# A change to a kernel

A Trainium2 kernel in raw Bass. Each change is traced through the code before it is run; then its result is given, and at the end why.

## The inputs

From the reference program:

~~~python
D_MODEL = 1024
BATCH = 1
SEQ = 512
DEPTH = 1
HEAD_DIM = 64
H_NSA = 4
H_DIL = 6
H_SB = 6
DIL_PAIRS = ((128, 1), (512, 4), (2048, 16))
N_DIL_GROUPS = len(DIL_PAIRS)
H_PER_DIL = H_DIL // N_DIL_GROUPS
CMP_LEN = 32
CMP_STRIDE = 16
CMP_HIDDEN = 128
SEL_BLOCK = 64
SEL_TOPK = 16
WIN_NSA = 512
Q_BLOCK = 128
D_FF = 4 * D_MODEL
N_SOFTMAX_HEADS = H_NSA + H_DIL
RMS_EPS = 1e-6
NEG_INF = -1e30
FORCE_BONUS = 1e4
NSA_Q_W = H_NSA * HEAD_DIM
NSA_KV_W = 6 * HEAD_DIM
NSA_GATE_W = 3 * H_NSA
DIL_W = 3 * H_DIL * HEAD_DIM
SB_W = 3 * H_SB * HEAD_DIM
D_PROJ = NSA_Q_W + NSA_KV_W + NSA_GATE_W + DIL_W + SB_W
PROJ_SPLITS = (NSA_Q_W, NSA_Q_W + NSA_KV_W, NSA_Q_W + NSA_KV_W + NSA_GATE_W,
               NSA_Q_W + NSA_KV_W + NSA_GATE_W + DIL_W)
D_CAT = (H_NSA + H_PER_DIL + H_SB) * HEAD_DIM
DEPTH_2 = 2
CHUNK = 64
N_MIXERS = 2
RWKV_HEAD = 64
RWKV_HEADS = D_MODEL // RWKV_HEAD
DECAY_LORA = 64
AAA_LORA = 64
MV_LORA = 32
GATE_LORA = 160
GN_EPS = 64e-5
CONV_WIDTH = 31
def setup_inputs(seed=0):
    out = dict(first_inputs(seed))
    for name, value in second_inputs(seed + 1).items():
        if name != "x":
            out[name + "_2"] = value
    return out
def setup_inputs(seed=0):
    import zlib
    import numpy as np
    out = dict(_drawn_inputs(seed))
    spreads = {}
    factors = {'norm_mix': 3.493,
     'qk_gain_nsa': 8.0,
     'qk_gain_dil': 8.0,
     'cmp_pe': 2.995,
     'mem_norm_g_2': 8.0,
     'norm_xattn_g_2': 8.0,
     'rwkv_w1_2': 3.434,
     'rwkv_w2_2': 3.43,
     'rwkv_ln_g_2': 3.316,
     'rwkv_ln_b_2': 8.0,
     'conv_b_in_2': 7.59,
     'conv_dw_b_2': 4.285,
     'conv_ln_g_2': 2.875,
     'conv_ln_b_2': 8.0,
     'conv_b_out_2': 5.16}
    for name, (base, spread) in spreads.items():
        noise = np.random.default_rng([zlib.crc32(name.encode()), seed]).standard_normal(out[name].shape)
        drawn = base * np.exp(spread * noise) if base else spread * noise
        out[name] = jnp.asarray(drawn.astype(out[name].dtype))
    for name, factor in factors.items():
        out[name] = (out[name] * factor).astype(out[name].dtype)
    return out
~~~

## The kernel

This version passes the check below. Parts that the changes do not touch are left out, as marked.

~~~python
from contextlib import ExitStack
import numpy as np
import concourse.bass as bass
from concourse import mybir
F32 = mybir.dt.float32
F32R = mybir.dt.float32r
ACT = mybir.ActivationFunctionType
ALU = mybir.AluOpType
AX = mybir.AxisListType
P = 128
T = 512
D = 1024
KD = D // P
# ... lines 14 to 43 left out
CONST_SIZES = [("ident", 128), ("blockones", 128), ("negtri", 128), ("m4", 512), ("cum", 129), ("own", 2 * HEAD_TILES - 2 + 64),
               ("fan_scale", 1), ("fan_bias", 1),
               ("dist", 4 * 512), ("dist_cmp", 4 * 32),
               ("fan", HEAD_TILES * P), ("pick", 4 * HEAD_TILES - 2), ("spread", HEAD_TILES * P)]
CST = {}
_at = 0
for _n, _s in CONST_SIZES:
    CST[_n] = _at
    _at += _s
N_CONST = _at
N_KEEP = CST["dist"]
class Signal:
    def __init__(self, nc, name):
        self.sem = nc.alloc_semaphore(name)
# ... lines 58 to 62 left out
        self.sem, self.base = signal.sem, signal.base
# ... lines 64 to 75 left out
class Core:
    def __init__(self, nc):
# ... lines 78 to 80 left out
        self.chunk = 0
# ... lines 82 to 107 left out
    def cst(self, name, w):
        return self.consts[:, CST[name]:CST[name] + w]
# ... lines 110 to 118 left out
class Start:
    EPS = [1e-6, 64e-6, 64e-5, 1e-5, 1.0]
    def __init__(self, k, a, hs, st):
# ... lines 122 to 124 left out
        self.vecs, self.consts, self.made = k.marks("vecs_landed", "consts_landed", "made")
# ... lines 126 to 129 left out
        self.handed = self.marks[3]
# ... lines 131 to 144 left out
    def scalar(self, act):
# ... lines 146 to 148 left out
        act.dma_start(k.consts[:, :], self.a["consts"][:, 0:N_KEEP]).then_inc(self.consts.sem, 16)
# ... lines 150 to 160 left out
        act.wait_ge(self.consts.sem, self.consts(16))
# ... lines 162 to 194 left out
def open_ring(k, arena, n_chunks):
# ... lines 196 to 199 left out
    k.first, k.limit = k.chunk, k.chunk + n_chunks
# ... lines 201 to 219 left out
class Linear:
    def __init__(self, k, m_tiles, kt, src, act=None, vector=None, pool=None, width=T, feed=None, unroll=False,
# ... lines 222 to 230 left out
        self.marks = k.marks("chunk_used", "bank_free", "weights_hi", "weights_lo", "fed")
# ... lines 232 to 235 left out
        self.chunk, self.c0 = k.chunk, k.chunk - k.first
        self.n_split = min(N, k.limit - k.chunk - AHEAD)
        self.lead = k.lead
        self.n_load = min(N, k.limit - k.chunk - self.lead)
        self.ending = self.n_split < N
        self.raw, self.w, self.slots = k.raw, k.w, k.slots()
        k.chunk += N
# ... lines 243 to 249 left out
        if feed is not None:
            k.advance(kt, "fed")
    def sync(self, sp):
        used, free, hi_r, lo_r, fed = self.marks
        lead = self.lead
        def load(i, j):
# ... lines 256 to 260 left out
            at = self.chunk + j + lead
# ... lines 262 to 270 left out
    def tensor(self, pe):
        k, src, kt, per, width = self.k, self.src, self.kt, self.per, self.width
        used, free, hi_r, lo_r, fed = self.marks
# ... lines 274 to 293 left out
        for i in range(self.n_groups) if by_tile else passes(
# ... lines 295 to 297 left out
            if first_group and self.feed is not None:
                assert per == 1
                for q in range(kt):
                    pe.wait_ge(fed.sem, fed(q + 1))
# ... lines 302 to 350 left out
    def split_hi(self, e, i, n):
        used, free, hi_r, lo_r, fed = self.marks
# ... lines 353 to 357 left out
    def split_lo(self, e, i, n):
        used, free, hi_r, lo_r, fed = self.marks
# ... lines 360 to 380 left out
    def scalar(self, e):
        k, per = self.k, self.per
        used, free, hi_r, lo_r, fed = self.marks
# ... lines 384 to 391 left out
        if self.norm:
# ... lines 393 to 395 left out
            e.activation(k.root[:, :], k.ps[:, 4 - self.bank, :], ACT.Sqrt, scale=1.0 / D, bias=k.bias[1e-6]
# ... lines 397 to 403 left out
    def gpsimd(self, e):
        k, per = self.k, self.per
        used, free, hi_r, lo_r, fed = self.marks
# ... lines 407 to 466 left out
class ClosingTile:
# ... lines 468 to 495 left out
    def sums(self, pe, h):
        product, added, squared, summed, root, inverse, spread = self.closing
# ... lines 498 to 502 left out
    def spreads(self, pe, h):
        k, (product, added, squared, summed, root, inverse, spread) = self.k, self.closing
# ... lines 505 to 507 left out
        mm.then_inc(spread.sem, 1)
# ... lines 509 to 519 left out
    def squares(self, act):
        k, (product, added, squared, summed, root, inverse, spread) = self.k, self.closing
        act.wait_ge(self.last.added.sem, self.last.added(KD - 2))
        for h in range(2):
# ... lines 524 to 526 left out
            act.activation(k.root[:, 2 * h:2 * h + 2], k.ps[:, 4 + 2 * h:6 + 2 * h, 0], ACT.Sqrt, scale=1.0 / D,
# ... lines 528 to 544 left out
    def wait_spread(self, e, h):
        spread = self.closing[6]
        e.wait_ge(spread.sem, spread(h + 1))
# ... lines 548 to 550 left out
def residual(k, kt, src, tmp, per=1, bias=None, squares=True, gain=None, feed=None, early=None, bank=0, ready=None, prev=None,
# ... lines 552 to 610 left out
    stage.handed = lo_r
# ... lines 612 to 621 left out
        self.sp, self.at, self.gw, self.valid = tile("sb_sp", 2, 1280), tile("sb_at", 2, 1280), tile("gates_w", KD, 12), \
# ... lines 623 to 635 left out
        return Linear(self.k, N_PROJ, KD, hs, act=self.in_scalar, vector=self.in_vector, pool=self.in_pool,
                      fill=self.in_tensor, unroll=True, norm=True, ready=ready)
    def wait(self, e, name, n):
        e.wait_ge(self.s[name].sem, self.s[name](n))
    def done(self, ins, name, n=1):
        ins.then_inc(self.s[name].sem, n)
# ... lines 642 to 829 left out
def prepare_mixers(k, a, pr, vt, far, kc, vc):
# ... lines 831 to 833 left out
    tr, te, sq_r, ss_r, rt_r, inv_r, sp_r, nr, picked = k.sig(
        "transposed", "transposed_out", "squared", "heads_summed", "root", "inverse", "spread", "normed", "picks_loaded")
# ... lines 836 to 839 left out
    with k.tile("hn_sq", [P, 4, T], F32) as sq, k.tile("hn_rt", [P, 2, T], F32) as rt, \
# ... lines 841 to 845 left out
        def _(sp):
            c = CST["fan"]
            sp.dma_start(pos[:, :], a["cmp_pe"]).then_inc(placed.sem, 16)
            sp.dma_start(w1[:, :, :], a["cmp_w1"]).then_inc(ld.sem, 16)
            sp.dma_start(far[:, c - N_KEEP:], a["consts"][:, c:CST["pick"]]).then_inc(picked.sem, 16)
            sp.dma_start(w2[:, :], a["cmp_w2"]).then_inc(w2_ld.sem, 16)
            sp.dma_start(far[:, 0:c - N_KEEP], a["consts"][:, N_KEEP:c]).then_inc(k.sig("distances_loaded").sem, 16)
        @block.tensor
        def _(pe):
# ... lines 855 to 861 left out
            for t in range(n):
# ... lines 863 to 865 left out
                c, o = CST["own"] + 2 * HEAD_TILES - 2 - t // 2 * 2, 64 * (t % 2)
                pe.matmul(k.ps[o:o + 64, 0, :], k.consts[:, c:c + 64], sq[:, t % 4, :], start=(t < 2), stop=(t >= n - 2)
# ... lines 868 to 879 left out
            for t in range(n):
# ... lines 881 to 884 left out
                c = CST["fan"] - N_KEEP + t * P
# ... lines 886 to 1191 left out
def first_block(k, a):
    nc = k.nc
    with ExitStack() as outer:
# ... lines 1195 to 1197 left out
        with ExitStack() as mixers:
# ... lines 1199 to 1203 left out
            with ExitStack() as st:
# ... lines 1205 to 1207 left out
                run(k, start, projection.linear(hs, start.handed), projection)
                k.retire(*(f"x{m}_landed" for m in range(KD)))
            far = tile(mixers, "dist", CST["pick"] - N_KEEP)
# ... lines 1211 to 1229 left out
        up_down = mlp(k, room, hid, tmp, w_out.handed, recurrence.load)
# ... lines 1231 to 1255 left out
        stages.append(Linear(k, half, KD, k.ahead, act=act, vector=vector, norm=(n == 0), bank=4, prev=KD,
                             ready=ready if n == 0 else None))
# ... lines 1258 to 1263 left out
class Feed:
    def __init__(self, rec, i, whole, before=None):
        self.k, self.rec, self.i, self.whole, self.before = rec.k, rec, i, whole, before
        self.n = whole.shape[1]
        self.marks = rec.k.marks("mix_based", "mix_made", "fed_hi", "fed")
        self.handed = self.marks[3]
        rec.k.advance(KD, "mix_based", "mix_made", "fed_hi", "fed")
    def base(self, act, m):
        based, made, hi, fed = self.marks
        rec = self.rec
        rec.wait(act, "h_made", m + 1)
        if m >= self.n:
            act.wait_ge(fed.sem, fed(m - self.n + 1))
        act.activation(self.whole[:, m % self.n, :], rec.h[:, m, :], ACT.Copy, scale=rec.keep(self.i, m)).then_inc(based.sem, 1)
    def mix(self, v, m):
        based, made, hi, fed = self.marks
# ... lines 1280 to 1283 left out
    def rounded(self, act, m):
        based, made, hi, fed = self.marks
# ... lines 1286 to 1289 left out
    def rest(self, v, m):
        based, made, hi, fed = self.marks
        v.wait_ge(hi.sem, hi(m + 1))
        v.tensor_tensor(self.rec.xs.lo[:, m, :], self.whole[:, m % self.n, :], as_float(self.rec.xs.hi[:, m, :]), ALU.subtract
                        ).then_inc(fed.sem, 1)
# ... lines 1295 to 1373 left out
            self.feed.mix(v, m)
            if m:
                self.feed.rest(v, m - 1)
        self.feed.rest(v, KD - 1)
class Recurrence:
    C = NB
    MID = 64
    ORDER = (0, 4, 1, 5, 2, 6, 3, 7)
    SOON = 5
    def __init__(self, k, a, low):
        self.k, self.a = k, a
        at = lambda kb: Arena(k, low + 1024 * kb)
        self.xs = at(32).split("xs", KD, T)
        self.h, self.vv = at(64).tile("h", KD, T), at(64).tile("vv", KD, T)
        self.RA, self.decay = at(80).tile("RA", 2, KD, T), at(80).tile("decay", KD, NB, P)
        self.K, self.first = at(112).tile("K", KD, T), at(112).tile("xm_first", KD, T)
        self.rate, self.mixes = at(128).tile("rate", KD, T), at(128).tile("mixes", 6, T)
        s = at(144)
        self.inner_g, self.rt = s.tile("inner_g", 2, T), s.tile("kk_rt", T)
        self.sm, self.omka, self.keeps = s.tile("sm", KD, 12), s.tile("one_minus_ka", KD), s.tile("one_minus_mu", 48)
        self.picks = s.tile("picks", 4 * HEAD_TILES - 2)
        s = at(151)
        self.lora_a = at(151).tile("lora_a", KD, 288)
        self.xm, self.sq, self.wb = s.tile("xm", 4, T), s.tile("sqk", 2, T), s.tile("lora_b", 2, D)
        self.xm_last = at(151).tile("xm_last", 6, T)
        self.inner_w, self.inner_a, self.spread = s.tile("inner_w", T), s.tile("inner_a", T), s.tile("spread", D)
        assert s.at <= k.nc.sbuf_usable_end // 64 * 64
        s = at(163)
        self.E, self.Em, self.t0 = s.tile("E", 2, NB, P + 1), s.tile("Em", 2, NB, P + 1), at(172).tile("t0", T)
        s = at(151)
        self.outer, self.Ta, self.Tb = s.tile("outer", 2, 256), s.tile("Ta", 8, 64), s.tile("Tb", 8, 64)
        self.bonus = s.tile("bonus_rows", T)
        self.q0, self.q1, self.q2, self.q3 = (s.tile(n, 32, 32) for n in ("blocks0", "blocks1", "blocks2", "blocks3"))
        self.Tt = s.tile("Tt", 8, P)
        late = Arena(k, low)
        self.U, self.U64, self.X = late.tile("U", 8, P), late.tile("U64", 8, 64), late.tile("X", NB, P)
        self.M, self.MR = late.tile("M", 8, 3, P), late.tile("MR", 2, 8, P)
        self.AT, self.KT, self.VT, self.BT = late.tile("AT", NB, P), late.tile("KT", NB, P), late.tile("VT", NB, P), \
            late.tile("BT", 2, NB, P)
        self.G = late.tile("G", 2, NB, P)
        self.S, self.Ss, self.Spc, self.SA = late.tile("S", P), late.tile("Ss", 2, P), late.tile("Spc", P), \
            late.tile("SA", 2, P)
        self.wide = late.tile("spread_late", D)
        self.turned = (self.q1, self.q2), (late.tile("blocks4", 32, 32), late.tile("blocks5", 32, 32))
        assert late.at <= low + 64 * 1024
        self.m = {n: k.marks(n) for n in (
            "lora_loaded", "lora_based", "lora_mixed", "mix_used", "lora_inner", "h_made", "constant_made",
            "heads_summed", "kk_root", "kk_inverse", "rate_sums", "rates", "rate_gains",
            "decay_sums", "decays", "key_gained", "bonus_in", "bonus_sums", "bonus_kept", "spread_sums", "bonus_out",
            "cumulated", "grown", "spread", "key_normed", "vec", "small", "early_products", "gathered", "zeroed", "solve",
# ... lines 1424 to 1430 stand in the diff
    def wait(self, e, name, n):
        e.wait_ge(self.m[name].sem, self.m[name](n))
    def done(self, ins, name, n=1):
        ins.then_inc(self.m[name].sem, n)
    def half(self, hh):
        return slice(64 * hh, 64 * hh + 64)
    def chunk(self, i):
        return slice(i * P, (i + 1) * P)
    def keep(self, i, m):
        return self.keeps[:, 8 * i + m:8 * i + m + 1]
    def load(self, e):
        for dst, src in ((self.lora_a[:, :, :], self.a["lora_a"]), (self.wb[0:65, :, :], self.a["lora_b"][0:65, 0:2, :]),
                         (self.picks[:, :], self.a["consts"][:, CST["pick"]:CST["spread"]]),
                         (self.spread[0:2 * KD, :], self.a["consts"][0:2 * KD, CST["spread"]:CST["spread"] + D])):
            self.done(e.dma_start(dst, src), "lora_loaded", 16)
    def build(self, last):
        k = self.k
        used, self.free = k.marks("chunk_used", "bank_free")
        self.feed_k = Feed(self, 2, self.first)
        inputs = MixInputs(self, self.feed_k, last)
        self.k_used, self.k_free = k.marks("chunk_used", "bank_free")
        keys = Linear(k, KD, KD, self.xs, act=self.keys_scalar, vector=self.keys_vector, ready=self.feed_k.handed,
                      fill=self.keys_tensor, release=True, unroll=True)
        self.feed_r = Feed(self, 0, self.xm, keys)
        self.r_used, self.r_free = k.marks("chunk_used", "bank_free")
        queries = Linear(k, KD, KD, self.xs, act=self.queries_scalar, vector=self.queries_vector, pool=self.queries_pool,
                         ready=self.feed_r.handed, fill=self.queries_tensor, release=True, unroll=True, middle=self.queries_middle)
        self.feed_v = Feed(self, 3, self.xm_last, queries)
        self.v_used, self.v_free = k.marks("chunk_used", "bank_free")
        values = Linear(k, KD, KD, self.xs, act=self.values_scalar, vector=self.values_vector, middle=self.values_middle, ready=self.feed_v.handed,
                        fill=self.values_tensor, unroll=True)
# ... lines 1462 to 1468 stand in the diff
            feed.base(act, t - KD + 1 + feed.n)
        if t == KD - 1:
            feed.rounded(act, 0)
            for m in range(1, KD - 1):
                feed.rounded(act, m)
                if m - 1 + feed.n < KD:
                    feed.base(act, m - 1 + feed.n)
    def next_vector(self, v, feed, t):
        if 0 <= t - KD + 1 + feed.n < feed.n:
            feed.mix(v, t - KD + 1 + feed.n)
        if t == KD - 1:
            feed.rest(v, 0)
            for m in range(1, KD):
                feed.rest(v, m)
                if m - 1 + feed.n < KD:
                    feed.mix(v, m - 1 + feed.n)
    def heads_sum(self, pe, m):
        c = HEAD_TILES * 2 - 2 - 2 * m
        pe.wait_ge(self.k_free.sem, self.k_free(m + 1 + RING))
        self.done(pe.matmul(self.k.ps[0:2 * KD, 7, :], self.picks[:, c:c + 2 * KD], self.sq[:, m % 2, :], start=(m == 0),
                            stop=(m == KD - 1)), "heads_summed")
    def keys_tensor(self, pe, t):
        k, wait, done = self.k, self.wait, self.done
        if t == 0:
            wait(pe, "lora_inner", 4)
        else:
            wait(pe, "rates", t)
        done(pe.matmul(k.ps[:, 4, :], self.wb[0:64, 1, t * P:(t + 1) * P], self.inner_a[0:64, :], start=True, stop=True),
             "rate_sums")
        if t:
            wait(pe, "decays", t)
        for i in range(NB):
            mm = pe.matmul(k.ps[:, 5, self.chunk(i)], self.inner_w[0:65, self.chunk(i)], self.wb[0:65, 0, t * P:(t + 1) * P],
                           start=True, stop=True)
        done(mm, "decay_sums")
        if t:
            self.heads_sum(pe, t - 1)
    def keys_scalar(self, act, i, j):
        k, wait, done = self.k, self.wait, self.done
        t = 4 * i + j
        self.next_scalar(act, self.feed_r, t)
        act.wait_ge(self.k_used.sem, self.k_used(t + 1))
        act.activation(self.RA[:, 1, t, :], k.ps[:, j, :], ACT.Copy)
        if t >= 2:
            wait(act, "heads_summed", t - 1)
        act.activation(self.sq[:, t % 2, :], k.ps[:, j, :], ACT.Square, scale=k.vec("k_k", t)).then_inc(self.k_free.sem, 1)
        if t == KD - 1:
            self.feed_r.rounded(act, t)
        if t == 0:
            fed = self.feed_k.handed
            act.wait_ge(fed.sem, fed(KD))
# ... lines 1520 to 1526 left out
    def keys_vector(self, v, i, j):
        t = 4 * i + j
        self.next_vector(v, self.feed_r, t)
# ... lines 1530 to 1535 left out
    def spread_tensor(self, pe, p):
# ... lines 1537 to 1540 left out
        self.done(pe.matmul(self.k.ps[:, 6, :], self.spread[0:2 * KD, self.chunk(p)], self.rt[0:2 * KD, :], start=True,
                            stop=True), "spread")
    def bonus_tensor(self, pe, p):
        c = HEAD_TILES * 2 - 2 - 2 * p
        self.wait(pe, "bonus_in", p + 1)
        self.done(pe.matmul(self.k.ps[0:2 * KD, 7, :], self.picks[:, c:c + 2 * KD], self.t0[:, :], start=(p == 0),
                            stop=(p == KD - 1)), "bonus_sums")
    def queries_middle(self, pe, t):
        if t == 1:
            self.cumulate(pe, 1)
        if t:
            self.spread_tensor(pe, t - 1)
    def cumulate(self, pe, p):
        k = self.k
        if p:
            self.wait(pe, "grown", 2 * p)
        for i in range(NB):
            mm = pe.matmul(k.ps[:, 4 + i // 2, (i % 2) * (P + 1):(i % 2 + 1) * (P + 1)], self.decay[:, p, i, :],
                           k.cst("cum", P + 1), start=True, stop=True)
        self.done(mm, "cumulated")
    def queries_tensor(self, pe, t):
        if t == 0:
            self.heads_sum(pe, KD - 1)
            self.wait(pe, "rates", KD)
            self.wait(pe, "decays", KD)
            self.cumulate(pe, 0)
        elif t + 1 < KD:
            self.cumulate(pe, t + 1)
        if t == KD - 1:
            self.early_products(pe, 0)
        elif t:
            self.bonus_tensor(pe, t - 1)
    def grow(self, act, p):
        k, wait, done = self.k, self.wait, self.done
        wait(act, "cumulated", p + 1)
        if p >= 2:
            wait(act, "vec", 4 * p - 4)
            wait(act, "small", 3 * p - 3)
        for out, sign in ((self.Em, 1.0), (self.E, -1.0)):
            done(act.activation(out[:, p % 2, :, :].rearrange("p (a b) t -> p a (b t)", a=2), k.ps[:, 4:6, 0:2 * (P + 1)],
                                ACT.Exp, scale=sign * DECAY), "grown")
    def queries_scalar(self, act, i, j):
        k, wait, done = self.k, self.wait, self.done
        t, rows = 4 * i + j, 2 * KD
        if t == 0:
            wait(act, "heads_summed", KD)
            done(act.activation(self.rt[0:rows, :], k.ps[0:rows, 7, :], ACT.Sqrt), "kk_root")
            self.grow(act, 0)
        self.next_scalar(act, self.feed_v, t)
        if t == KD - 1:
            self.feed_v.rounded(act, t)
        else:
            self.grow(act, t + 1)
# ... lines 1594 to 1599 stand in the diff
        wait, done = self.wait, self.done
        sm, E, Em = self.sm[:, p, :], self.E[:, p % 2], self.Em[:, p % 2]
        wait(g, "grown", 2 * p + 2)
        done(g.tensor_copy(sm[:, 0:4], Em[:, :, 0]), "small")
        done(g.tensor_copy(sm[:, 8:12], E[:, :, P]), "small")
        done(g.tensor_tensor(sm[:, 4:8], Em[:, :, 0], E[:, :, P], ALU.mult), "small")
    def queries_vector(self, v, i, j):
        t, rows = 4 * i + j, 2 * KD
        if t == 0:
            self.key_gain(v, KD - 1)
            self.wait(v, "kk_root", 1)
            self.done(v.tensor_scalar(self.rt[0:rows, :], self.rt[0:rows, :], 1e-12, None, ALU.max), "kk_inverse")
            self.wait(v, "kk_inverse", 1)
            self.done(v.reciprocal(self.rt[0:rows, :], self.rt[0:rows, :]), "kk_inverse")
        self.next_vector(v, self.feed_v, t)
        if t:
            self.scaled_vectors(v, t - 1)
    def scaled_vectors(self, v, p):
        k, wait, done = self.k, self.wait, self.done
        E, Em, r = self.E[:, p % 2], self.Em[:, p % 2], k.ps[:, p % 4, :]
        cut = lambda t: t.rearrange("p (c t) -> p c t", c=NB)
        R_, A_, K_, B_ = self.RA[:, 0, p, :], self.RA[:, 1, p, :], self.K[:, p, :], self.rate[:, p, :]
        v.wait_ge(self.r_used.sem, self.r_used(p + 1))
        wait(v, "key_gained", p + 1)
        if p:
            wait(v, "bonus_sums", p)
        done(v.scalar_tensor_tensor(self.t0[:, :], r, k.vec("r_k", p), K_, ALU.mult, ALU.mult), "bonus_in")
        wait(v, "spread", p + 1)
        done(v.scalar_tensor_tensor(A_, A_, k.vec("k_k", p), k.ps[:, 6, :], ALU.mult, ALU.mult), "key_normed")
        wait(v, "grown", 2 * p + 2)
        v.tensor_tensor(cut(R_), cut(r), E[:, :, 1:P + 1], ALU.mult).then_inc(self.r_free.sem, 1)
        wait(v, "bonus_in", p + 1)
        done(v.tensor_tensor(cut(K_), cut(K_), Em[:, :, 1:P + 1], ALU.mult), "vec")
        wait(v, "key_normed", p + 1)
        done(v.tensor_tensor(B_, A_, B_, ALU.mult), "vec")
        wait(v, "vec", 4 * p + 2)
        done(v.scalar_tensor_tensor(cut(A_), cut(A_), -1.0, E[:, :, 0:P], ALU.mult, ALU.mult), "vec")
        done(v.tensor_tensor(cut(B_), cut(B_), Em[:, :, 1:P + 1], ALU.mult), "vec")
    def values_middle(self, pe, t):
        if t == 1:
            self.spread_tensor(pe, KD - 1)
        for p in ((), (2,), (), (5,), (7,), (), (), ())[t]:
            self.early_products(pe, p)
    def values_vector(self, v, i, j):
        if i == 0 and j == 0:
            self.scaled_vectors(v, KD - 1)
    def values_tensor(self, pe, t):
        if t < 2:
            self.bonus_tensor(pe, KD - 2 + t)
        if t == 2:
            self.wait(pe, "vec", 4 * KD - 3)
        for p in ((1,), (3,), (4,), (6,), (), (), (), ())[t]:
            self.early_products(pe, p)
    def early_products(self, pe, p):
        k, wait = self.k, self.wait
        if p == 0:
            wait(pe, "grown", 2 * KD)
        else:
            wait(pe, "gathered", 4 * p)
        wait(pe, "vec", 4 * p + 4)
        for q in self.ORDER:
            i, o = q % NB, self.half(q // NB)
            mm = pe.matmul(k.ps[:, 4 + q // NB, self.chunk(i)], self.rate[o, p, self.chunk(i)],
                           self.RA[o, 1, p, self.chunk(i)], start=True, stop=True)
        self.done(mm, "early_products")
    def gather(self, act, p):
        k = self.k
        blocks = self.q0 if p < 4 else self.q3
        at = slice(8 * (p % 4), 8 * (p % 4) + 8)
        self.wait(act, "early_products", p + 1)
        if p == 4:
            self.wait(act, "vec", 4 * KD)
            self.wait(act, "small", 3 * KD)
        for g in range(4):
            s = slice(32 * g, 32 * g + 32)
            self.done(act.activation(blocks[s, :, at].rearrange("p t u -> p u t"),
                                     k.ps[s, 4:6, :].rearrange("p b (u t) -> p (b u) t", u=4)[:, :, s], ACT.Copy),
                      "gathered")
    def values_scalar(self, act, i, j):
        k, wait, done = self.k, self.wait, self.done
        t = 4 * i + j
        if t == 0:
            fed = self.feed_v.handed
            act.wait_ge(fed.sem, fed(KD))
        for p in ((0,), (2,), (), (5,), (7,), (), (), ())[t]:
            self.gather(act, p)
        act.wait_ge(self.v_used.sem, self.v_used(t + 1))
        act.activation(self.vv[:, t, :], k.ps[:, j, :], ACT.Copy).then_inc(self.v_free.sem, 1)
# ... lines 1688 to 1693 stand in the diff
        wait, done = self.wait, self.done
        base = 67 * batch
        blocks, n, x = (self.q0, self.q1, self.q0) if batch == 0 else (self.q3, self.q0, self.q3)
        if batch:
            wait(v, "solve", 67)
        wait(v, "gathered", 16 * batch + 16)
        done(v.transpose(n[:, :, :], blocks[:, :, :]), "solve")
        wait(v, "solve", base + 1)
        done(v.memset(x[:, :, :], 0.0), "solve")
        wait(v, "solve", base + 2)
        done(v.memset(x[:, :, :].rearrange("p a b -> p (a b)")[:, 0:1024:33], 1.0), "solve")
        yield
        for s in range(31):
            rows, cols = 31 - s, s + 1
            tmp = self.outer[:, s % 2, 0:rows * cols].rearrange("p (a b) -> p a b", a=rows)
            wait(v, "solve", base + 3 + 2 * s)
            done(v.tensor_tensor(tmp, n[:, s + 1:32, s].unsqueeze(2).to_broadcast([P, rows, cols]),
                                 x[:, s, 0:cols].unsqueeze(1).to_broadcast([P, rows, cols]), ALU.mult), "solve")
            wait(v, "solve", base + 4 + 2 * s)
            done(v.tensor_tensor(x[:, s + 1:32, 0:cols], x[:, s + 1:32, 0:cols], tmp, ALU.add), "solve")
            if s < 30:
                yield
        wait(v, "solve", base + 65)
        if batch:
            v.wait_ge(self.v_used.sem, self.v_used(KD))
        turned, straight = self.turned[batch]
        done(v.transpose(turned[:, :, :], x[:, :, :]), "solve")
        done(v.transpose(straight[:, :, :], x[:, :, :].rearrange("p t s -> p s t")), "solve")
        yield
    def place(self, g, p):
        wait, done = self.wait, self.done
        wait(g, "solve", 67 * (p // 4) + 67)
        if p:
            wait(g, "sa_seed", p)
            wait(g, "g_sums", p)
        turned, straight = self.turned[p // 4]
        at = slice(8 * (p % 4), 8 * (p % 4) + 8)
        for b in range(4):
            s = slice(32 * b, 32 * b + 32)
            done(g.tensor_copy(self.Tt[s, :, s], turned[s, :, at].rearrange("p t u -> p u t")), "placed")
        for b, (dst, c) in enumerate(((self.Ta, 0), (self.Tb, 32), (self.Ta, 32))):
            s = slice(32 * b, 32 * b + 32)
            done(g.tensor_copy(dst[s, :, c:c + 32], straight[s, :, at].rearrange("p t u -> p u t")), "placed")
        done(g.tensor_copy(self.Tb[0:32, :, 0:32], straight[0:32, :, at].rearrange("p t u -> p u t")), "placed")
    def tokens_tensor(self, pe, p):
        k, wait, done = self.k, self.wait, self.done
        if p == 0:
            wait(pe, "gathered", 4 * KD)
            wait(pe, "bonus_kept", 1)
# ... lines 1743 to 1750 left out
        for n, src in enumerate((self.RA[:, 1, p, :], self.rate[:, p, :], self.K[:, p, :], self.vv[:, p, :])):
            for i in range(NB):
                mm = pe.transpose(k.ps[:, 3 + n, self.chunk(i)], src[:, self.chunk(i)], k.ident)
            done(mm, "by_token")
    def tokens_scalar(self, act, p):
        k, wait, done = self.k, self.wait, self.done
# ... lines 1757 to 1770 left out
    def products_tensor(self, pe, p, n):
        k, wait, done = self.k, self.wait, self.done
# ... lines 1773 to 1781 left out
        ra = self.RA[o, :, p, self.chunk(i)]
        pe.matmul(bank[:, 0:256], self.rate[o, p, self.chunk(i)], ra, start=True, stop=True)
        done(pe.matmul(bank[:, 256:512], self.K[o, p, self.chunk(i)], ra, start=True, stop=True), "products")
    def products_vector(self, v, p, n):
        k, wait, done = self.k, self.wait, self.done
# ... lines 1787 to 1791 left out
        if p >= 2 and n == 0:
            wait(v, "y_sums", 4 * (p - 1))
# ... lines 1794 to 1803 left out
        k, wait, done = self.k, self.wait, self.done
# ... lines 1805 to 1815 left out
        k, wait, done = self.k, self.wait, self.done
# ... lines 1817 to 1825 left out
        k, wait, done = self.k, self.wait, self.done
# ... lines 1827 to 1837 left out
        k, wait, done = self.k, self.wait, self.done
# ... lines 1839 to 1845 left out
        k, wait, done = self.k, self.wait, self.done
# ... lines 1847 to 1852 left out
    def g_tensor(self, pe, p):
        k, wait, done = self.k, self.wait, self.done
        wait(pe, "t64_taken", p + 1)
        for q in self.ORDER:
            i, o = q % NB, self.half(q // NB)
            mm = pe.matmul(k.ps[o, 7, self.chunk(i)], self.AT[:, i, o], self.Tt[:, q, :], start=True, stop=True)
        done(mm, "g_sums")
    def seed_kv(self, pe, p):
        k, wait, done = self.k, self.wait, self.done
        if p:
            wait(pe, "state_made", 6 * p)
        wait(pe, "by_token_taken", 4 * p + 4)
        for i in range(NB - 1):
            mm = pe.matmul(k.ps[:, 1, self.chunk(i)], self.KT[:, i, :], self.VT[:, i, :], start=(i == 0), stop=False,
                           skip_group_check=True)
        done(mm, "kv_seed")
    def seed_sa(self, pe, p):
        k, wait, done = self.k, self.wait, self.done
# ... lines 1871 to 1879 left out
    def seed_y(self, pe, p):
        k, wait, done = self.k, self.wait, self.done
        if p:
            wait(pe, "y_taken", p)
        for q in self.ORDER:
            i, o = q % NB, self.half(q // NB)
            mm = pe.matmul(k.ps[o, 2, self.chunk(i)], self.VT[:, i, o], self.M[:, q, 1, :], start=(i == 0), stop=False,
                           skip_group_check=True)
        done(mm, "y_seed")
    def sa_tensor(self, pe, p, i):
        k, wait, done = self.k, self.wait, self.done
        wait(pe, "state_made", 6 * p + 2 * i)
        wait(pe, "g_taken", 4 * p + 4)
        done(pe.matmul(k.ps[:, 0, self.chunk(i)], self.G[:, p % 2, i, :], self.S[:, :], start=False, stop=True,
                       skip_group_check=True), "sa_sums")
    def state_tensor(self, pe, p, i):
        k, wait, done = self.k, self.wait, self.done
        wait(pe, "sa_made", NB * p + i + 1)
        done(pe.matmul(k.ps[:, 1, self.chunk(i)], self.BT[:, p % 2, i, :], self.SA[:, i % 2, :], start=False, stop=True,
                       skip_group_check=True), "state_sums")
    def y_tensor(self, pe, p, i):
        k, wait, done = self.k, self.wait, self.done
        wait(pe, "sa_made", NB * p + i + 1)
        if i:
            wait(pe, "state_scaled", 3 * p + i)
            pe.matmul(k.ps[:, 2, self.chunk(i)], self.Ss[:, i % 2, :], self.RA[:, 0, p, self.chunk(i)], start=False,
                      stop=False, skip_group_check=True)
        for hh in range(2):
            o = self.half(hh)
            mm = pe.matmul(k.ps[o, 2, self.chunk(i)], self.SA[:, i % 2, o], self.MR[:, p % 2, NB * hh + i, :], start=False,
                           stop=True, skip_group_check=True)
        done(mm, "y_sums")
    def state_vector(self, v, p, i):
        k, wait, done = self.k, self.wait, self.done
        sm = self.sm[:, p, :]
        wait(v, "state_sums", 3 * p + i + 1)
        for hh in range(2):
            o = self.half(hh)
            n = k.ps[o, 1, i * P + 64 * hh:i * P + 64 * hh + 64]
            if i == 0:
# ... lines 1920 to 1922 left out
                else:
                    wait(v, "state_zeroed", 1)
# ... lines 1925 to 1930 left out
    def scaled_vector(self, v, p, i):
        wait, done = self.wait, self.done
# ... lines 1933 to 1937 left out
        if n >= 2:
            wait(v, "y_sums", n - 1)
        done(v.tensor_scalar(self.Ss[:, i % 2, :], self.S[:, :], sm[:, i:i + 1], None, ALU.mult), "state_scaled")
    def sa_vector(self, v, p, i):
        k, wait, done = self.k, self.wait, self.done
# ... lines 1943 to 1947 left out
        if n >= 2:
            wait(v, "y_sums", n - 1)
        done(v.tensor_copy(self.SA[:, i % 2, :], k.ps[:, 0, self.chunk(i)]), "sa_made")
    def u32_scalar(self, act, p):
        k, wait, done = self.k, self.wait, self.done
        wait(act, "u32", p + 1)
        wait(act, "zeroed", 4)
        if p:
            wait(act, "t32", p)
        sums = k.ps[:, 6, :].rearrange("p (u t) -> p u t", u=8)
        for r, c in ((32, 0), (96, 32)):
            done(act.activation(self.U[r:r + 32, :, 2 * c:2 * c + 32], sums[r:r + 32, :, c:c + 32], ACT.Copy), "u32_taken")
    def ak_v_scalar(self, act, p):
        k, wait, done = self.k, self.wait, self.done
        wait(act, "ak_v", p + 1)
        if p:
            wait(act, "sa_seed", p)
        done(act.activation(self.X[:, :, :], k.ps[:, 5, :].rearrange("p (c t) -> p c t", c=NB), ACT.Copy), "ak_v_taken")
    def t32_scalar(self, act, p):
        k, wait, done = self.k, self.wait, self.done
        wait(act, "l32", p + 1)
        wait(act, "placed", 8 * p + 8)
        done(act.activation(self.Tb[32:64, :, 0:32], k.ps[32:64, 7, :].rearrange("p (u t) -> p u t", u=8)[:, :, 0:32],
                            ACT.Copy), "l32_taken")
        wait(act, "t32", p + 1)
        for r in (0, 64):
            done(act.activation(self.Tt[r:r + 32, :, r + 32:r + 64].rearrange("p (b u) t -> p b u t", b=2),
                                k.ps[r:r + 32, 3:5, :].rearrange("p b (u t) -> p b u t", u=4)[:, :, :, r + 32:r + 64],
                                ACT.Copy), "t32_taken")
    def u64_scalar(self, act, p):
        k, wait, done = self.k, self.wait, self.done
        wait(act, "u64", p + 1)
        if p:
            wait(act, "t64", p)
        done(act.activation(self.U64[64:128, :, :], k.ps[64:128, 5, :].rearrange("p (u t) -> p u t", u=8), ACT.Copy),
             "u64_taken")
    def t64_scalar(self, act, p):
        k, wait, done = self.k, self.wait, self.done
        wait(act, "t64", p + 1)
        done(act.activation(self.Tt[0:64, :, 64:128], k.ps[0:64, 6, :].rearrange("p (u t) -> p u t", u=8), ACT.Copy),
             "t64_taken")
    def g_scalar(self, act, p):
        k, wait, done = self.k, self.wait, self.done
        wait(act, "g_sums", p + 1)
        if p >= 2:
            wait(act, "sa_sums", 3 * (p - 1))
        for i in range(NB):
            done(act.activation(self.G[:, p % 2, i, :], k.ps[:, 7, self.chunk(i)], ACT.Copy, scale=self.sm[:, p, i:i + 1]),
                 "g_taken")
    def y_scalar(self, act, p):
        k, wait, done = self.k, self.wait, self.done
        wait(act, "y_sums", 4 * p + 4)
        done(act.activation(self.RA[:, 0, p, :], k.ps[:, 2, :], ACT.Copy), "y_taken")
    def spread_late(self, pe, p):
        k, wait, done = self.k, self.wait, self.done
# ... lines 2003 to 2009 stand in the diff
        self.done(v.tensor_tensor(self.vv[:, p, :], self.vv[:, p, :], self.k.ps[:, 3, :], ALU.mult), "bonus_out")
    def tensor(self, pe):
        self.tokens_tensor(pe, 0)
        for q in range(8):
            self.products_tensor(pe, 0, q)
        self.u32_tensor(pe, 0, 0, self.SOON)
        self.ak_v_tensor(pe, 0, 0, self.SOON)
        self.u32_tensor(pe, 0, self.SOON, 8)
        self.ak_v_tensor(pe, 0, self.SOON, 8)
        self.seed_kv(pe, 0)
        self.t32_tensor(pe, 0)
        self.u64_tensor(pe, 0)
        self.spread_late(pe, 0)
        self.t64_tensor(pe, 0)
        self.g_tensor(pe, 0)
        self.seed_sa(pe, 0)
        self.seed_y(pe, 0)
        for p in range(KD):
            n, more = p + 1, p + 1 < KD
            self.state_tensor(pe, p, 0)
            if more:
                self.tokens_tensor(pe, n)
            self.y_tensor(pe, p, 0)
            self.sa_tensor(pe, p, 1)
            if more:
                for q in range(4):
                    self.products_tensor(pe, n, q)
            self.state_tensor(pe, p, 1)
            if more:
                for q in range(4, 8):
                    self.products_tensor(pe, n, q)
            self.sa_tensor(pe, p, 2)
            self.y_tensor(pe, p, 1)
            if more:
                self.u32_tensor(pe, n, 0, self.SOON)
                self.ak_v_tensor(pe, n, 0, self.SOON)
            self.state_tensor(pe, p, 2)
            if more:
                self.u32_tensor(pe, n, self.SOON, 8)
                self.ak_v_tensor(pe, n, self.SOON, 8)
            self.sa_tensor(pe, p, 3)
            if more:
                self.t32_tensor(pe, n)
# ... lines 2053 to 2063 stand in the diff
    def scalar(self, act):
        self.tokens_scalar(act, 0)
        self.u32_scalar(act, 0)
        self.ak_v_scalar(act, 0)
        self.t32_scalar(act, 0)
        self.u64_scalar(act, 0)
        self.t64_scalar(act, 0)
        self.g_scalar(act, 0)
        for p in range(KD):
            n, more = p + 1, p + 1 < KD
            if more:
                self.tokens_scalar(act, n)
                self.u32_scalar(act, n)
                self.ak_v_scalar(act, n)
                self.t32_scalar(act, n)
                self.u64_scalar(act, n)
            self.y_scalar(act, p)
            if more:
                self.t64_scalar(act, n)
                self.g_scalar(act, n)
    def gpsimd(self, g):
        fed = self.feed_v.handed
        g.wait_ge(fed.sem, fed(KD))
        self.wait(g, "key_normed", KD)
        for t in (self.Tt, self.Ta, self.Tb):
            self.done(g.memset(t[:, :, :], 0.0), "zeroed")
        self.wait(g, "zeroed", 3)
        self.place(g, 0)
        g.wait_ge(self.v_used.sem, self.v_used(KD))
        self.wait(g, "placed", 8)
        self.done(g.memset(self.U[:, :, :], 0.0), "zeroed")
        for p in range(KD):
            if p:
                self.place(g, p)
    def vector(self, v):
        self.wait(v, "small", 3 * KD)
        self.wait(v, "vec", 4 * KD)
        for _ in self.solve_steps(v, 0):
            pass
        steps = self.solve_steps(v, 1)
        v.wait_ge(self.v_used.sem, self.v_used(KD))
        self.done(v.memset(self.S[:, :], 0.0), "state_zeroed")
        for q in range(8):
            self.products_vector(v, 0, q)
        for q in range(self.SOON, 8):
            self.queries_vector_mask(v, 0, q)
        self.bonus_vector(v, 0)
        def some(p, count):
            for _ in range(count if p < 3 else 0):
                next(steps, None)
# ... lines 2114 to 2140 left out
class GroupNorm:
    def __init__(self, k, a, recurrence, z, mem, sq, ms, room):
        self.k, self.a, self.z, self.mem, self.sqm, self.ms = k, a, z, mem, sq, ms
        self.y, self.bonus, self.inner = recurrence.RA[:, 0], recurrence.vv, recurrence.inner_g
        self.wb, self.picks = room.tile("gwb", 2, D), room.tile("gpick", -(-(N_CONST - CST["pick"]) // 8) * 8)
# ... lines 2146 to 2148 left out
        self.memory = k.marks("squared", "summed", "root", "inverse", "normed", "fed_hi", "fed")
        self.loaded = k.marks("lora_loaded", "memory_loaded")
        self.splits = k.marks("weights_hi", "weights_lo")
        self.handed, self.fed = self.marks[12], self.memory[6]
# ... lines 2153 to 2155 left out
        k.advance(KD, "gn_mean", "gn_centred", "gn_squared", "gn_summed", "gn_spread", "lora_out", "gn_scaled", "gn_shifted",
                  "gn_done", "z_hi", "z_lo", "squared", "normed", "fed_hi", "fed")
# ... lines 2158 to 2160 left out
    def sync(self, sp):
# ... lines 2162 to 2165 left out
        sp.dma_start(self.picks[:, 0:N_CONST - CST["pick"]], a["consts"][:, CST["pick"]:N_CONST]).then_inc(ld.sem, 16)
# ... lines 2167 to 2180 left out
    def tensor(self, pe):
        k, y, rows = self.k, self.y, 2 * KD
        me, ce, sq, va, rt, iv, sp_r, go, n1, n2, nd, zh, zl = self.marks
        squared, summed, root, inverse, normed, hi, fed = self.memory
# ... lines 2185 to 2189 left out
        def variance(m):
            pe.wait_ge(sq.sem, sq(m + 1))
            c = CST["own"] + HEAD_TILES * 2 - 2 - 2 * m
            pe.matmul(k.ps[0:rows, 2, :], k.consts[:, c:c + rows], self.sqt[:, m % 2, :], start=(m == 0),
# ... lines 2194 to 2206 left out
    def fill(self, pe, t):
# ... lines 2208 to 2213 left out
        if 1 <= t <= KD:
            if t >= 2:
                pe.wait_ge(n1.sem, n1(t - 1))
            c = CST["spread"] - CST["pick"] + (t - 1) * P
            pe.matmul(k.ps[:, 4, :], self.picks[0:rows, c:c + P], self.rtt[0:rows, 1, :], start=True, stop=True
                      ).then_inc(sp_r.sem, 1)
    def scalar(self, act):
        k, y, rows = self.k, self.y, 2 * KD
        me, ce, sq, va, rt, iv, sp_r, go, n1, n2, nd, zh, zl = self.marks
        squared, summed, root, inverse, normed, hi, fed = self.memory
# ... lines 2224 to 2244 left out
        act.activation(k.root[:, 0:MEM], k.ps[:, 4, 0:MEM], ACT.Sqrt, scale=1.0 / D, bias=k.bias[1e-6]).then_inc(root.sem, 1)
# ... lines 2246 to 2266 left out
    def vector(self, v):
        k, y, rows = self.k, self.y, 2 * KD
        me, ce, sq, va, rt, iv, sp_r, go, n1, n2, nd, zh, zl = self.marks
        squared, summed, root, inverse, normed, hi, fed = self.memory
# ... lines 2271 to 2276 left out
        def memory_rest(m):
            v.wait_ge(hi.sem, hi(m + 1))
            v.tensor_tensor(self.ms.lo[:, m, :], self.mem[:, m, :], as_float(self.ms.hi[:, m, :]), ALU.subtract
                            ).then_inc(fed.sem, 1)
# ... lines 2281 to 2289 left out
        def shift(m):
            v.wait_ge(n1.sem, n1(m + 1))
            v.scalar_tensor_tensor(y[:, m, :], y[:, m, :], k.vec("ln_b", m), self.bonus[:, m, :], ALU.add, ALU.add
# ... lines 2293 to 2334 left out
class Attention:
    U = 16
    def __init__(self, k, km, vt, at):
# ... lines 2338 to 2343 left out
        self.handed = self.marks[9]
# ... lines 2345 to 2357 left out
        return Linear(k, KD, KD, k.ahead, vector=vector, act=act, fill=self.tensor_step, norm=True, bank=4, unroll=True,
                      ready=ready, prev=KD)
# ... lines 2360 to 2452 left out
class Conformer:
    PAIR_OPS = 2 * (TAPS - PE_TAPS)
    BOUNDS = (0, 0, 12, 34, 48, 70, 96, 118, 140)
    def __init__(self, k, at, top, ready, prev):
# ... lines 2457 to 2465 left out
        self.norm = k.marks("gn_mean", "gn_centred", "gn_squared", "gn_var", "gn_root", "gn_inverse", "gn_scaled",
                            "gn_shifted", "fed_hi", "fed")
        self.handed = self.norm[9]
# ... lines 2469 to 2475 left out
        k.advance(KD, "gn_centred", "gn_squared", "gn_scaled", "gn_shifted", "fed_hi", "fed")
# ... lines 2477 to 2565 left out
    def memory_vector(self, v, i, j):
# ... lines 2567 to 2569 left out
        me, ce, sq, va, rt, iv, n1, n2, hi, fed = self.norm
        self.taps_vector(v, self.BOUNDS[KD], 4 * self.PAIR_OPS)
        v.wait_ge(me.sem, me(1))
        for m in range(KD):
            v.scalar_tensor_tensor(y[:, m, :], k.ps[:, 0, :], -1.0 / D, y[:, m, :], ALU.mult, ALU.add).then_inc(ce.sem, 1)
# ... lines 2575 to 2577 left out
        def rest(m):
            v.wait_ge(hi.sem, hi(m + 1))
            v.tensor_tensor(self.out.lo[:, m, :], y[:, m, :], as_float(self.out.hi[:, m, :]), ALU.subtract
                            ).then_inc(fed.sem, 1)
# ... lines 2582 to 2588 left out
    def memory_scalar(self, act, i, j):
        k, y, m = self.k, self.y, 4 * i + j
        me, ce, sq, va, rt, iv, n1, n2, hi, fed = self.norm
# ... lines 2592 to 2598 left out
        if m == 14:
            act.wait_ge(va.sem, va(1))
            act.activation(self.rt[:, :], k.ps[:, 1, :], ACT.Sqrt, scale=1.0 / D, bias=k.bias[1e-5]).then_inc(rt.sem, 1)
# ... lines 2602 to 2615 left out
    before = 0
# ... lines 2617 to 2705 left out
def second_block(k, a, recurrence, result):
# ... lines 2707 to 2712 left out
    k.lead, k.first, k.limit = RING + AHEAD, k.chunk, k.n_chunks
# ... lines 2714 to 2717 left out
    ms, km, vt = at(32).split("ms", KD, MEM), at(48).tile("km", KD, MEM), at(56).tile("vt", 2, D)
# ... lines 2719 to 2728 left out
    kv = Linear(k, 2 * KD, KD, ms, act=keys_scalar, width=MEM, ready=gn.fed, fill=gn.fill, unroll=True)
    out = residual(k, KD, z, tmp, gain="xattn0", ready=gn.handed, prev=0, fill=keys.turn, early=keys.turned)
    stages = [gn, kv, out]
    for layer in range(2):
        attention = Attention(k, km, vt, at)
        q = attention.queries(out.handed)
        os_ = residual(k, KD, attention.out, tmp, gain=f"ffn{layer}", ready=attention.handed, prev=KD)
        ffn = conv_ffn(k, layer, at, tmp, os_.handed, gain="mix1" if layer == 0 else None,
# ... lines 2737 to 2740 left out
        conformer = Conformer(k, at, top, ffn[-1].handed, KD)
        again = MemoryKeys(k, km, vt, turned)
        kv = conformer.memory(again, ms)
        out = residual(k, KD, conformer.out, tmp, bias="cb_out", gain="xattn1", ready=conformer.handed, prev=2 * KD,
# ... lines 2745 to 2748 left out
def build(nc, a, out):
# ... lines 2750 to 2754 left out
    k.root = nc.alloc_sbuf_tensor("root", [P, T], F32)
    k.vecs = nc.alloc_sbuf_tensor("vecs", [P, N_VEC], F32)
    k.consts = nc.alloc_sbuf_tensor("consts", [P, N_KEEP], F32)
# ... lines 2758 to 2760 left out
    k.ps = nc.alloc_psum_tensor("ps", [P, 8, 512], F32)
# ... lines 2762 to 2784 left out
def layout(i):
# ... lines 2786 to 2818 left out
    lora_b = np.zeros((4, P, D), lora_a.dtype)
# ... lines 2820 to 2823 left out
    return {
        "x": act(n["x"][0]), "mem": act(n["mem_2"][0]), "wall": wall,
        "vecs": np.ascontiguousarray(np.concatenate([vecs[m] for m, _ in VEC_SIZES], axis=1)),
        "consts": constants(), "valid": (np.arange(P)[:, None] >= 31).astype(np.float32),
# ... lines 2828 to 2834 left out
def constants():
# ... lines 2836 to 2851 left out
    c["spread"] = np.concatenate([(p == 2 * m + q // 64) for m in range(HEAD_TILES)], axis=1)
# ... lines 2853 to 2857 left out
def kernel(**inputs):
# ... lines 2859 to 2869 left out
    return np.ascontiguousarray(y.transpose(2, 1, 0)).reshape(1, T, D)
~~~

## The check

Each version is built for the chip and then run in the instruction-level simulator with its race detector on. The run must end, and the outputs must be finite and agree with the reference within bounds. A version can fail by a data race, a semaphore race, a deadlock, NaN or inf, wrong values, a read of memory that it has not written, or a refusal by the build. The simulator fills memory that was never written with NaN and refuses most reads of bytes that still belong to an earlier tile. The race detector takes semaphore waits and drains, with what follows from them, as order. Queue order serves between TensorE's matmuls and transposes, except in the row-tile case below; on another engine it does not order a compute instruction's write after an earlier compute instruction's read, whatever the distance. It also counts as data races, when nothing orders them, two engines on one PSUM bank and 32-partition quadrant, reads included; two matmuls from different row tiles of one tiling mode into one bank and quadrant; and two Pool instructions in which different Q7 cores both read or both write the same 16 partitions, the cores being counted from each operand's start partition. A wait on an engine's compute instruction covers its earlier compute instructions. Most reads of SBUF or PSUM bytes last written under another tensor's name are refused, padding included.

## Change 1, to the kernel above

~~~diff
--- before.py
+++ after.py
@@ -1424,7 +1424,8 @@
             "placed", "by_token", "by_token_taken", "products", "masked", "ak_v", "ak_v_taken", "u32", "u32_taken",
             "t32", "t32_taken", "l32", "l32_taken", "u64", "u64_taken", "t64", "t64_taken", "g_sums", "g_taken",
             "sa_seed", "kv_seed", "y_seed", "sa_sums", "sa_made", "state_sums", "state_made", "state_scaled", "state_kept",
-            "state_zeroed", "y_sums", "y_taken", "spread_loaded")}
+            "state_zeroed", "y_sums", "y_taken", "spread_loaded",
+            "bonus_cleared")}
         k.advance(64, "lora_loaded")
         k.advance(KD, "spread")
         k.advance(4, "zeroed")
@@ -1462,7 +1463,7 @@
         self.stages = inputs, keys, queries, values, self
     def sync(self, sp):
         sp.wait_ge(self.v_used.sem, self.v_used(KD))
-        self.done(sp.dma_start(self.wide[0:2 * KD, :], self.a["consts"][0:2 * KD, CST["spread"]:CST["spread"] + D]),
+        self.done(sp.dma_start(self.wide[:, :], self.a["consts"][:, CST["spread"]:CST["spread"] + D]),
                   "spread_loaded", 16)
     def next_scalar(self, act, feed, t):
         if 0 <= t - KD + 1 + feed.n < feed.n:
@@ -1594,6 +1595,10 @@
     def queries_pool(self, g, i, j):
         wait, done = self.wait, self.done
         t = 4 * i + j
+        if t == 0:
+            fed = self.feed_r.handed
+            g.wait_ge(fed.sem, fed(KD))
+            done(g.memset(self.bonus[:, :], 0.0), "bonus_cleared")
         for p in (0, 1) if t == 0 else (t + 1,) if t + 1 < KD else ():
             self.small(g, p)
     def small(self, g, p):
@@ -1688,6 +1693,7 @@
         for p in ((1,), (3,), (4,), (6,), (), (), (), ())[t]:
             if p == 4:
                 wait(act, "bonus_sums", KD)
+                wait(act, "bonus_cleared", 1)
                 done(act.activation(self.bonus[0:2 * KD, :], k.ps[0:2 * KD, 7, :], ACT.Copy), "bonus_kept")
             self.gather(act, p)
     def solve_steps(self, v, batch):
@@ -2003,7 +2009,7 @@
         wait(pe, "t32_taken", 2 * p + 2)
         wait(pe, "bonus_kept", 1)
         wait(pe, "spread_loaded", 16)
-        done(pe.matmul(k.ps[:, 3, :], self.wide[0:2 * KD, self.chunk(p)], self.bonus[0:2 * KD, :], start=True, stop=True),
+        done(pe.matmul(k.ps[:, 3, :], self.wide[:, self.chunk(p)], self.bonus[:, :], start=True, stop=True),
              "spread_sums")
     def bonus_vector(self, v, p):
         self.wait(v, "spread_sums", p + 1)
@@ -2053,11 +2059,11 @@
             self.y_tensor(pe, p, 2)
             if more:
                 self.u64_tensor(pe, n)
-                self.seed_kv(pe, n)
+                self.spread_late(pe, n)
             self.y_tensor(pe, p, 3)
             if more:
                 self.t64_tensor(pe, n)
-                self.spread_late(pe, n)
+                self.seed_kv(pe, n)
                 self.g_tensor(pe, n)
                 self.seed_sa(pe, n)
                 self.seed_y(pe, n)
~~~

### Trace

1. Hunks in order.
 - A mark `bonus_cleared` is added.
 - `sync` loads `wide[:, :]`, all 128 partitions, instead of rows 0 to 15.
 - `queries_pool` at t == 0 waits for feed_r's `fed(KD)` and memsets `bonus` (128 x 512 fp32).
 - `values_scalar`, before gather 4, waits for `bonus_cleared`, then copies bank 7 into bonus rows 0:16.
 - `spread_late` contracts over 128 partitions of `wide` and `bonus` into bank 3.
 - In `tensor`, `seed_kv(n)` (bank 1) and `spread_late(n)` (bank 3) change places.

2. Address of `bonus`. The arena restarts at `s = at(151)`. `outer` is 2*256*4 = 2048 B, `Ta` and `Tb` are 8*64*4 = 2048 B each, and `bonus` is 512*4 = 2048 B. So `bonus` lies at low+157 KiB to low+159 KiB. `xm` (4 slots of 2 KiB) starts at 151, so its slot 3 is 157 to 159. `xm_last` (6 slots of 2 KiB) also starts at 151, so its slot 3 covers exactly the same bytes. `lora_a` (9216 B) covers them earlier too.

3. Does the memset race with feed_r on `xm` slot 3? Slot 3 serves m = 3 and m = 7. `rest` increments fed after `v.wait_ge(hi.sem, hi(m + 1))`, so fed(8) follows both the last rounding and the last subtraction. The line `g.wait_ge(fed.sem, fed(KD))` therefore orders the memset after them.

4. Does the memset race with feed_v, which fills `xm_last` during the queries stage? With n = 6, `next_scalar` bases m = t - 7 + 6 = t - 1: t = 1 gives m = 0, t = 4 gives m = 3, and t = 6 gives m = 5. At t = 7 the remaining m = 6, 7 go to slots 0 and 1. Slot 3 is thus written by `act.activation(self.whole[:, m % self.n, :], ...)` at t = 4. Earlier on that queue, at t = 1, `grow(act, 2)` runs `wait(act, "small", 3 * p - 3)`, a wait for 3. Pool issues `small(g, 0)` after the memset, and a wait on a Pool instruction covers its earlier ones. The order is fixed: memset first, base of m = 3 second. There is no race, and that very order has a consequence.

5. What do rows 16 to 127 of those bytes hold afterwards? The base of m = 3 writes all 128 partitions of slot 3 under the name `xm_last`, and `feed.mix(v, 3)` follows on the same slot. Nothing memsets `bonus` again: `queries_pool` clears it only at t == 0. The zeros are gone before the values stage begins.

6. Rewrite in `values_scalar`: at t = 0 it waits for feed_v's `fed(KD)`, so slot 3 is no longer in use. At t = 2 the tuple `((1,), (3,), (4,), ...)` gives p = 4 and the copy writes `self.bonus[0:2 * KD, :]`, rows 0 to 15 only. `bonus_cleared` is long since 1, so that wait passes, but it does not restore rows 16 to 127.

7. First reader: `spread_late(pe, 0)`, before the loop in `tensor`. It waits for `t32_taken` 2, `bonus_kept` 1 and `spread_loaded` 16, then reads `self.bonus[:, :]`. Rows 16 to 127 were last written under `xm_last`. The check refuses such a read. Numerically the weights there are zero, since `c["spread"]` is `p == 2 * m + q // 64`, at most 15, so finite stale data would add nothing; the refusal does not depend on values.

8. `wide`: its offset in the late arena is 4+2+2+12+8+6+4+4+3 = 45 KiB, so it covers 45 to 49, over `xs`. The DMA waits for `v_used(KD)`, after the last values matmul read `xs`. All 128 rows are now written under `wide`, and `consts` has 128 partitions. That operand is sound.

9. Legality: the matmul has K = 128, N = 512 fp32, one bank, as the Trainium skill's PSUM page allows. The memset is Pool on SBUF, legal.

10. The swap in the loop starts with n = 1, after the p = 0 read. `seed_kv(n)` waits for `state_made` 6n, `by_token_taken` 4n+4; it now sits behind `y_tensor(p, 3)` and `t64_tensor(n)`. `spread_late(n)` waits for `t32_taken`, given by ACT before `u64_scalar(n)`. No cycle shows in the printed lines; Vector's order there (2114 to 2140) is left out. It comes later than step 7 anyway.

11. Weighing: the one certain fault is the loss of the cleared rows, because the memset is placed before the last tenant of the same bytes. The order in step 4 makes it hold on every schedule. The expected end is a refused read of `bonus` rows 16 to 127 at `spread_late(pe, 0)`, still holding `xm_last`.

Verdict before the run: it reads memory that it has not written, or goes out of bounds (chance of passing: 4 in 100).

### Result

The version read memory that it had not written, or went out of bounds.

~~~text
RuntimeError: Attempt to read data for sbuf tensor bonus_rows_68_3664 (id: 81) accessed memory that's potentially conflicting with
  - xm_last_58_3654 (line 71, 
~~~

## Why change 1 failed

Another version passed the same check. Against the failing version:

~~~diff
--- before.py
+++ after.py
@@ -1595,10 +1595,6 @@
     def queries_pool(self, g, i, j):
         wait, done = self.wait, self.done
         t = 4 * i + j
-        if t == 0:
-            fed = self.feed_r.handed
-            g.wait_ge(fed.sem, fed(KD))
-            done(g.memset(self.bonus[:, :], 0.0), "bonus_cleared")
         for p in (0, 1) if t == 0 else (t + 1,) if t + 1 < KD else ():
             self.small(g, p)
     def small(self, g, p):
@@ -1646,6 +1642,10 @@
         for p in ((), (2,), (), (5,), (7,), (), (), ())[t]:
             self.early_products(pe, p)
     def values_vector(self, v, i, j):
+        if i == 0 and j == 0:
+            fed = self.feed_v.handed
+            v.wait_ge(fed.sem, fed(KD))
+            self.done(v.memset(self.bonus[:, :], 0.0), "bonus_cleared")
         if i == 0 and j == 0:
             self.scaled_vectors(v, KD - 1)
     def values_tensor(self, pe, t):
~~~

`bonus` lies at low+157 to 159 KiB (after 6 KiB of `outer`, `Ta` and `Tb` from 151). Slot 3 of `xm_last` is 151 + 3*2 = 157, the same bytes. `queries_pool` cleared `bonus` at t == 0. At t == 4 `next_scalar` ran `feed.base` with m = 3, writing that slot on all 128 partitions. ACT's `wait(act, "small", 3 * p - 3)` in `grow(act, 2)` at t == 1 fixes that order. The later copy rewrites only `self.bonus[0:2 * KD, :]`, so rows 16 to 127 still belong to `xm_last` when `self.bonus[:, :]` is read.

The message names `bonus_rows` and `xm_last`. The reader is likely `spread_late(pe, 0)`, the only printed reader of `bonus`.

The deciding rule, most reads of bytes last written under another name are refused, comes from the check and the message. The old kernel read only the 16 rows it had copied.

The repair moves the memset to `values_vector` behind `fed(KD)` of feed_v, after the last use of the slot, a real cure. On a chip the rows meet zero weights, since `p == 2 * m + q // 64` reaches 15 at most, so finite leftovers would add nothing: only the checker objects (not run on a chip).

The trace in hindsight. The forecast was right. Steps 4 to 7 decided it: m = 3 lands on the cleared bytes at t == 4, `grow(act, 2)` waits for `small` 3 behind the memset, and the copy restores 16 rows of 128. The recount agrees: 6 KiB before `bonus`, 45 KiB before `wide`, m = t - 1 for six slots. Step 10 rested partly on left-out Vector lines; the passing version keeps the exchange of `seed_kv` and `spread_late` and the wider `wide` load, so the simulator accepts both. The trace named no second fault.

To carry over. When a matmul is widened to rows that only an early memset fills, check every tile sharing those bytes for a write between the memset and the read; place the clear after the last such tenant.
